# A change to a kernel

A Trainium2 kernel in raw Bass. Each change is traced through the code before it is run; then its result is given, and at the end why.

## The inputs

From the reference program:

~~~python
D_MODEL = 1024
BATCH = 1
SEQ = 256
DEPTH = 2
CHUNK = 64
N_A = DEPTH // 2
N_B = DEPTH - N_A
N_DENSE = (DEPTH + 1) // 2
N_MOE = DEPTH // 2
CONV_WIDTH = 31
HEAD_DIM = 64
N_HEADS = D_MODEL // HEAD_DIM
N_KV_HEADS = 4
GROUP = N_HEADS // N_KV_HEADS
WINDOW_CHUNKS = 2
NUM_BUCKETS = 32
MAX_DISTANCE = 128
D_FF = 2816
N_EXPERTS = 8
TOP_K = 2
D_FF_EXPERT = 3584
EPS = 1e-6
kernel_name = "yoco_conformer_swa_sink_moe"
_drawn_inputs = setup_inputs
def setup_inputs(seed: int = 0) -> dict:
    key = jax.random.key(seed)
    ks = jax.random.split(key, 32)
    f32 = jnp.float32
    def nrm(k, shape, fan_in):
        return jax.random.normal(k, shape, f32) * (fan_in ** -0.5)
    def gain(k, shape):
        return jnp.ones(shape, f32) + 0.01 * jax.random.normal(k, shape, f32)
    def small(k, shape, scale=0.01):
        return scale * jax.random.normal(k, shape, f32)
    D = D_MODEL
    return {
        "x": jax.random.normal(ks[0], (BATCH, SEQ, D), f32),
        "norm_mix_g": gain(ks[1], (DEPTH, D)),
        "norm_ffn_g": gain(ks[2], (DEPTH, D)),
        "conv_pw1_w": nrm(ks[3], (N_A, D, 2 * D), D),
        "conv_pw1_b": small(ks[4], (N_A, 2 * D)),
        "conv_dw_w": nrm(ks[5], (N_A, CONV_WIDTH, D), CONV_WIDTH),
        "conv_dw_b": small(ks[6], (N_A, D)),
        "conv_ln_g": gain(ks[7], (N_A, D)),
        "conv_ln_b": small(ks[8], (N_A, D)),
        "conv_pw2_w": nrm(ks[9], (N_A, D, D), D),
        "conv_pw2_b": small(ks[10], (N_A, D)),
        "kv_norm_g": gain(ks[11], (D,)),
        "w_k": nrm(ks[12], (D, N_KV_HEADS * HEAD_DIM), D),
        "w_v": nrm(ks[13], (D, N_KV_HEADS * HEAD_DIM), D),
        "w_q": nrm(ks[14], (N_B, D, N_HEADS * HEAD_DIM), D),
        "attn_sinks": small(ks[15], (N_B, N_HEADS), 0.5),
        "w_o": nrm(ks[16], (N_B, N_HEADS * HEAD_DIM, D), N_HEADS * HEAD_DIM),
        "rel_bias": small(ks[17], (NUM_BUCKETS, N_HEADS), 0.5),
        "ffd_w_gate": nrm(ks[18], (N_DENSE, D, D_FF), D),
        "ffd_w_up": nrm(ks[19], (N_DENSE, D, D_FF), D),
        "ffd_w_down": nrm(ks[20], (N_DENSE, D_FF, D), D_FF),
        "moe_router_w": nrm(ks[21], (N_MOE, D, N_EXPERTS), D),
        "moe_router_b": small(ks[22], (N_MOE, N_EXPERTS)),
        "moe_w_gate": nrm(ks[23], (N_MOE, N_EXPERTS, D, D_FF_EXPERT), D),
        "moe_w_up": nrm(ks[24], (N_MOE, N_EXPERTS, D, D_FF_EXPERT), D),
        "moe_w_down": nrm(ks[25], (N_MOE, N_EXPERTS, D_FF_EXPERT, D), D_FF_EXPERT),
        "final_norm_g": gain(ks[26], (D,)),
    }
def setup_inputs(seed=0):
    import zlib
    import numpy as np
    out = dict(_drawn_inputs(seed))
    spreads = {}
    factors = {'kv_norm_g': 8.0,
     'attn_sinks': 64.0,
     'final_norm_g': 31.468,
     'conv_ln_b': 2.895,
     'moe_router_b': 8.0}
    for name, (base, spread) in spreads.items():
        noise = np.random.default_rng([zlib.crc32(name.encode()), seed]).standard_normal(out[name].shape)
        drawn = base * np.exp(spread * noise) if base else spread * noise
        out[name] = __import__('jax').numpy.asarray(drawn.astype(out[name].dtype))
    for name, factor in factors.items():
        out[name] = (out[name] * factor).astype(out[name].dtype)
    return out
~~~

## The kernel

This version passes the check below. Parts that the changes do not touch are left out, as marked.

~~~python
import math
from contextlib import ExitStack
import numpy as np
import concourse.bass as bass
from concourse import mybir
P = 128
S = 256
D = 1024
TT = S // P
DC = D // P
HALF = 512
CONV = 31
# ... lines 13 to 20 left out
E, F_EXP = 8, 3584
EB = F_EXP // HALF
# ... lines 23 to 51 left out
def spread(ap, dim, n):
    shape = list(ap.shape)
    shape[dim] = n
    return ap.broadcast_to(shape)
# ... lines 56 to 76 left out
def trunk(nc, x, norm_mix_g, norm_ffn_g, conv_pw1_w, conv_pw1_b, conv_dw_w, conv_dw_b, conv_ln_g,
# ... lines 78 to 81 left out
    with ctx:
        def sb(name, shape, dt=F32):
            return ctx.enter_context(nc.sbuf_tensor(name, shape, dt))
        def sem(name):
            return ctx.enter_context(nc.semaphore(name))
# ... lines 87 to 89 left out
        both = sb("both", [P, 2 * CHUNK + 2 * DC * S], F32R)
        ath = sb("ath", [P, 4, P], F32R)
        atl = sb("atl", [P, 4, P], F32R)
        hnl = sb("hnl", [P, TT, D], F32R)
        yh = sb("yh", [P, D], F32R)
        yl = sb("yl", [P, D], F32R)
# ... lines 96 to 98 left out
        xg_rows = sb("xg_rows", [P, D])
# ... lines 100 to 103 left out
        gB = sb("gB", [P, D])
        rw = sb("rw", [P, DC, E])
        nsinks = sb("nsinks", [P, HEADS])
        X = sb("X", [P, TT, D])
        R1 = sb("R1", [P, 2048])
        R2 = sb("R2", [P, DC * (S + CONV - 1)])
        R3 = sb("R3", [P, 3136])
        ident = sb("ident", [P, P])
        ones = sb("ones", [P, P])
        cv = sb("cv", [P, CV_ROWS])
        sinks = sb("sinks", [P, HEADS])
        rb = sb("rb", [P, E])
        ss = sb("ss", [P, 5, TT])
        ms = sb("ms", [P, 5, TT])
        rstd = sb("rstd", [P, 5, TT])
# ... lines 119 to 131 left out
        PB = [ctx.enter_context(nc.psum_tensor(f"bank{b}", [P, HALF], F32)) for b in range(8)]
        scratch = nc.dram_tensor("bias_scratch", [HEADS, CHUNK, DELTAS], F32).ap()
        token_rows = nc.dram_tensor("token_rows", [S + P, D], F32).ap()
        sum_rows = nc.dram_tensor("sum_rows", [S + P, D], F32).ap()
# ... lines 136 to 140 left out
        dw = R3[:, 2816:3072].rearrange("p (k w) -> p k w", k=DC)
        rows = R3[:, 0:1024]
        pw2_bias = R3[:, 0:1024]
        cvrows = R3[0:CV_ROWS, 1024:1152]
        sig = R3[:, 1024:1536].rearrange("p (b s) -> p b s", b=2)
        vA = R3[:, 1536:1536 + DVE_CHUNKS * S].rearrange("p (k s) -> p k s", k=DVE_CHUNKS)
        vB = R1[:, 0:PE_CHUNKS * S].rearrange("p (k s) -> p k s", k=PE_CHUNKS)
        taps = prob[:, :, :, :, :].rearrange("p b t h k -> p (b t h) k")
        x_unit = prob[:, :, :, :, :].rearrange("p b t h k -> p (b t h k)")[:, 0:TT * D].rearrange("p (t d) -> p t d", t=TT)
        ln_std = R1[:, 1024:1280]
        ln_rstd = R1[:, 1280:1536]
        diag = R3[:, 2560:2816].rearrange("p (t c) -> p t c", t=TT)
        onehot = R3[0:BUCKETS, 1152:1152 + DELTAS]
        relb = R3[0:BUCKETS, 1344:1344 + HEADS]
# ... lines 155 to 159 left out
        fsil = R3[:, 0:1024].rearrange("p (b c) -> p b c", b=2)
        fact = R3[:, 1024:2048].rearrange("p (b j s) -> p b j s", b=2, j=2)
        frest = R2[:, 0:2048].rearrange("p (b a c s) -> p b a c s", b=2, a=2, c=2)
        QT = R2[:, 0:2048].rearrange("p (k s) -> p k s", k=DC)
        KT = R3[:, 0:CHUNK + KV_HEADS * S]
        KTg = KT[:, CHUNK:].rearrange("p (j a s) -> p j a s", j=2, a=2)
        VB = R3[:, 1088:2112].rearrange("p (c d) -> p c d", c=4)
        probT = R1[:, :].rearrange("p (b t h q) -> p b t h q", b=2, t=TT, h=GROUP)
        softm = small[:, 0:192].rearrange("p (g v t h) -> p g v t h", g=KV_HEADS, v=6, t=TT)
        xgh = both[:, 2 * CHUNK + 2 * D:2 * CHUNK + 3 * D].rearrange("p (k s) -> p k s", k=DC)
        xgl = both[:, 2 * CHUNK + 3 * D:2 * CHUNK + 4 * D].rearrange("p (k s) -> p k s", k=DC)
        hn = prob[:, :, :, :, :].rearrange("p b t h k -> p b (t h k)")
# ... lines 172 to 177 stand in the diff
        gF = R2[:, 0:1024]
        y_rows = R2[:, 1024:2048]
        def col(a, n=TT * E):
            return small[:, a:a + n]
        def by_tile(a):
            return col(a).rearrange("p (t e) -> p t e", t=TT)
        logit, best, first, second = by_tile(0), by_tile(16), by_tile(32), by_tile(48)
        bestf, mask, rankm, comb = by_tile(64), by_tile(80), by_tile(96), by_tile(112)
        gap, gexp, g1, g2 = col(128, 2), col(130, 2), col(132, 2), col(134, 2)
        over, cum, wide, extra = col(136, 8), col(144, 8), col(152, 8), col(160, 4)
        tabf = col(200, 36)
        best_i = tab[:, 40:56].bitcast(U32).rearrange("p (t e) -> p t e", t=TT)
# ... lines 190 to 236 left out
        dve = sem("dve_chain")
# ... lines 238 to 246 left out
        biased = sem("biased")
        nmax_ready = sem("nmax_ready")
        exp_done = sem("exp_done")
        rden_ready = sem("rden_ready")
        prob_ready = sem("prob_ready")
        pT_done = sem("pT_done")
        pT_act = sem("pT_act")
        pv_done = sem("pv_done")
        o_ready = sem("o_ready")
        hn_ready = sem("hn_ready")
        hnh_ready = sem("hnh_ready")
        hnl_ready = sem("hnl_ready")
        hrT_done = sem("hrT_done")
# ... lines 260 to 265 stand in the diff
        rank_done = sem("rank_done")
        table_ready = sem("table_ready")
        slots_ready = sem("slots_ready")
        rows_done = sem("rows_done")
        rows_ready = sem("rows_ready")
        gathered = sem("gathered")
        xgh_ready = sem("xgh_ready")
        xgl_ready = sem("xgl_ready")
        gains_ready = sem("gains_ready")
        gate_step = sem("gate_step")
        cols_ready = sem("cols_ready")
        slot_count = sem("slot_count")
        row_step = sem("row_step")
# ... lines 279 to 352 left out
        def _(sp):
# ... lines 354 to 363 left out
            for j in range(4):
                load(U_PW1 + 2 * j, pw1[:, :, 256 * j:256 * j + 256], 8)
                load(U_PW1 + 2 * j + 1, pw1[:, :, D + 256 * j:D + 256 * j + 256], 8)
# ... lines 367 to 395 left out
            def load_pass(i, e):
                for u, (kind, b, part) in enumerate(expert_units()):
# ... lines 398 to 402 left out
                    else:
                        dst = slot(n).rearrange("p (k f) -> p k f", k=4)
                        src = (mg if kind == "g" else mu)[bass.ds(e, 1), :, 4 * part:4 * part + 4,
                                                          HALF * b:HALF * (b + 1)]
                    sp.dma_start(dst, src.rearrange("e p k f -> p (e k) f")).then_inc(slot_in[n % RING], 16)
            load_pass(0, 0)
            with sp.Fori(1, E) as e:
                load_pass(e, e)
            sp.wait_ge(table_ready, 1)
            passes = sp.value_load(tab[0:1, 32:33], min_val=E, max_val=MAX_PASSES)
            with sp.If(passes > E):
                with sp.Fori(E, passes) as i:
                    e = sp.value_load(tab[0:1, bass.ds(i, 1)], min_val=0, max_val=E - 1)
                    load_pass(i, e)
            sp.wait_ge(logits_done, TT)
            sp.dma_start(gF, spread(final_norm_g.rearrange("(a d) -> a d", a=1), 0, P)).then_inc(gf_in, 16)
            for t in range(TT):
                for half in range(2):
                    cols = slice(half * HALF, (half + 1) * HALF)
                    sp.wait_ge(final_ready, 2 * t + half + 1)
                    sp.dma_start(out[0, t * P:(t + 1) * P, cols], X[:, t, cols]).then_inc(stored, 16)
            sp.wait_ge(stored, 16 * 2 * TT)
        @block.gpsimd
        def _(pool):
            pool.memset(ident[:, :], 0.0).then_inc(consts, 1)
            pool.memset(ones[:, :], 1.0 / D).then_inc(consts, 1)
# ... lines 429 to 432 left out
            pool.affine_select(out=ident[:, :], in_=ident[:, :], compare_op=ALU.not_equal, fill=1.0, base=0,
                               pattern=[[-1, P]], channel_multiplier=1).then_inc(consts, 1)
            def root(n, t):
                pool.wait_ge(ms_ready, TT * n + t + 1)
                pool.tensor_tensor(rstd[:, n, t:t + 1], ms[:, n, t:t + 1], mhalf[:, t:t + 1],
# ... lines 438 to 441 left out
            pool.dma_start(pw2_bias, spread(conv_pw2_b, 0, P)).then_inc(pw2b_in, 16)
            pool.dma_start(sinks[:, :], spread(attn_sinks, 0, P)).then_inc(late_in, 16)
            pool.dma_start(rb[:, :], spread(moe_router_b, 0, P)).then_inc(late_in, 16)
            pool.dma_start(rw[:, :, :], moe_router_w[0].rearrange("(k p) e -> p k e", p=P)).then_inc(router_in, 16)
            pool.dma_start(gB[:, :], spread(norm_ffn_g[1:2, :], 0, P)).then_inc(router_in, 16)
            pool.wait_ge(bias_row, 1)
            pool.dma_start(scratch, spread(small[0:HEADS, 0:DELTAS].rearrange("h (a d) -> h a d", a=1), 1, CHUNK))\
# ... lines 449 to 452 left out
            pool.memset(ones[:, :], 1.0).then_inc(consts, 1)
# ... lines 454 to 456 left out
            pool.iota(iota_i, pattern=[[1, S]], base=0, channel_multiplier=0).then_inc(consts, 1)
            pool.iota(slot_i[:, :], pattern=[[-P, 2]], base=0, channel_multiplier=1).then_inc(slot_count, 1)
            pool.memset(tri, 1.0).then_inc(consts, 1)
            pool.wait_ge(consts, 9)
            pool.affine_select(out=tri, in_=tri, compare_op=ALU.is_gt, fill=0.0, base=0,
# ... lines 462 to 478 left out
            for g in range(KV_HEADS):
                pool.wait_ge(rden_ready, g + 1)
                for t in range(TT):
                    pool.tensor_tensor(prob[:, g % 2, t], prob[:, g % 2, t],
                                       spread(softm[:, g, 5, t, :].rearrange("p (h a) -> p h a", a=1), 2, BAND),
                                       ALU.mult).then_inc(prob_ready, 1)
# ... lines 485 to 487 left out
                    cut_bias(g + 2)
            for t in range(TT):
                pool.wait_ge(x_upd, B_X + 2 * (t + 1))
                pool.tensor_tensor(hn[:, t, :], X[:, t, :], gB[:, :], ALU.mult).then_inc(hn_ready, 1)
                root(3, t)
            pool.wait_ge(gains_ready, 1)
            for t in range(TT):
                pool.tensor_scalar(first[:, t, :], first[:, t, :], g1[:, t:t + 1], None, ALU.mult)
                ins = pool.tensor_scalar(second[:, t, :], second[:, t, :], g2[:, t:t + 1], None, ALU.mult)
            ins.then_inc(gate_step, 1)
            pool.wait_ge(gate_step, 1)
            pool.tensor_tensor(comb, first, second, ALU.add).then_inc(gate_step, 1)
# ... lines 500 to 506 stand in the diff
            for t, part in enumerate((0, 1, 0)):
                pool.dma_start(token_rows[t * P:(t + 1) * P, :], hn[:, part, :]).then_inc(tokens_out, 16)
            for t, part in enumerate((0, 1, 0)):
                pool.dma_start(sum_rows[t * P:(t + 1) * P, :], X[:, part, :]).then_inc(sums_begun, 16)
            pool.wait_ge(tokens_out, 48)
            pool.wait_ge(sums_begun, 48)
            pool.wait_ge(table_ready, 1)
            final = pool.value_load(tab[0:1, 33:34], min_val=E - 1, max_val=MAX_PASSES - 1)
            with pool.Fori(0, final) as i:
                pool.wait_ge(idx_ready, i + 1)
                pool.tensor_tensor(row_seen[:, 0:1], spare_row[:, :], spare_row[:, :], ALU.add)
                pool.tensor_copy(row_now[:, :], row_next[:, :]).then_inc(idx_moved, 1)
                pool.wait_ge(idx_ready, i + 2)
                pool.tensor_tensor(row_seen[:, 1:2], spare_row[:, :], spare_row[:, :], ALU.add)
# ... lines 521 to 524 left out
                pool.tensor_tensor(row_seen[:, 2:3], spare_row[:, :], spare_row[:, :], ALU.add)
                pool.indirect_dma_start(out=sum_rows[:, :],
                                        out_offset=bass.IndirectOffsetOnAxis(ap=row_now[:, 0:1], axis=0),
                                        in_=y_rows[:, :], in_offset=None, compute_op=ALU.add).then_inc(y_added, 16)
# ... lines 529 to 534 left out
        def _(sa):
# ... lines 536 to 544 left out
            def norm_square(n, t, junk):
# ... lines 546 to 549 left out
                sa.activation(junk[:, t * D:(t + 1) * D], X[:, t, :], ACT.Square,
# ... lines 551 to 559 left out
            for t in range(TT):
                sa.wait_ge(rstd_ready, t + 1)
                sa.mul(x_unit[:, t, 0:HALF], X[:, t, 0:HALF], rstd[:, 0, t:t + 1]).then_inc(unit_high, 1)
# ... lines 563 to 565 left out
            def make_taps(some):
                for m, (c, w) in some:
                    if m >= DIAGS:
                        sa.wait_ge(tap_used, m - DIAGS + 1)
                    sa.mul(taps[:, m % DIAGS, :], ident[:, :], dw[:, c, w:w + 1]).then_inc(tap_act, 1)
# ... lines 571 to 611 left out
            def high_parts(n, later=0):
                for h in range(2):
# ... lines 614 to 617 left out
                    sa.copy(wh[:, place(n, h), :], ring_half(n, h)).then_inc(wh_ready, 1)
# ... lines 619 to 622 left out
            def fact_high(i):
# ... lines 624 to 626 left out
                sa.copy(fact_parts(i)[0], fact[:, i % 2]).then_inc(facth_ready, 1)
# ... lines 628 to 631 left out
            for i in range(FB):
# ... lines 633 to 635 left out
                for c in range(2):
                    sa.copy(frest[:, i % 2, 0, c, :], PB[4 + c][:, S:]).then_inc(frest_ready, 1)
# ... lines 638 to 641 left out
                for c in range(2):
                    sa.copy(frest[:, i % 2, 1, c, :], PB[6 + c][:, S:]).then_inc(frest_ready, 1)
# ... lines 644 to 659 left out
            for a in range(2):
                sa.copy(KTg[64 * a:64 * a + 64, :, 1, :],
                        PB[0][64:128, :].rearrange("p (j s) -> p j s", j=2)).then_inc(k_evicted, 1)
            sa.wait_ge(v_evicted, 3)
            sa.copy(VB[:, 1:4:2, :], PB[1][:, :].rearrange("p (c d) -> p c d", c=2)).then_inc(v_evicted, 1)
# ... lines 665 to 676 left out
            def probs_T(g):
                for t in range(TT):
                    sa.wait_ge(pT_done, TT * g + t + 1)
                    sa.copy(probT[:, g % 2, t], PB[own_bank(g) + t][:, :]).then_inc(pT_act, 1)
# ... lines 681 to 697 left out
            high_parts(U_O + 3)
            high_parts(expert_at["g", 0, 0])
            def router_in_T(t):
                sa.wait_ge(hrT_done, t + 1)
                sa.copy(tokens(hrT[:, 0:4, :], t), PB[4 + 2 * t][:, :].rearrange("p (k s) -> p k s", k=4))\
                    .then_inc(hrT_act, 1)
            def token_high(t):
                sa.wait_ge(hn_ready, t + 1)
                sa.wait_ge(rstd_ready, 3 * TT + t + 1)
                sa.mul(hnh[:, t, :], hn[:, t, :], rstd[:, 3, t:t + 1]).then_inc(hnh_ready, 1)
            norm_square(3, 0, R1)
            router_in_T(0)
# ... lines 710 to 717 stand in the diff
                for half in range(2):
                    sa.wait_ge(rows_done, half + 1)
                    sa.copy(xg_rows[:, half * HALF:(half + 1) * HALF], PB[5 + half][:, :]).then_inc(rows_ready, 1)
            def take_xg(i):
                for q in range(2):
                    sa.wait_ge(gathered, 2 * i + q + 1)
                    sa.copy(xgh[:, 4 * q:4 * q + 4, :], PB[5 + q][:, :].rearrange("p (k s) -> p k s", k=4))\
                        .then_inc(xgh_ready, 1)
            def split_high(i, kind, b):
                for part in range(2):
                    high_parts(expert_at[kind, b, part], i)
            def silu(i, b):
                product_done(sa, expert_at["g", b, 1], i)
                sa.activation(act, PB[0][:, :], ACT.Silu).then_inc(sil_ready, 1)
            def act_high(i, b):
                sa.wait_ge(actT_done, i * EB + (b + 1))
                sa.copy(ath[:, :, :], PB[2][:, :].rearrange("p (j s) -> p j s", j=4)).then_inc(ath_ready, 1)
            def expert_pass(i, last):
# ... lines 736 to 742 left out
                sa.copy(gate_now[:, :], slot_sums[:, 2:3]).then_inc(gate_moved, 1)
                if last:
                    sa.wait_ge(place_done, 1)
                    sa.copy(placeT[:, :], PB[7][:, 0:S]).then_inc(place_ready, 1)
# ... lines 747 to 760 left out
                for half in range(2):
                    cols = slice(half * HALF, (half + 1) * HALF)
                    if last:
                        sa.mul(yh[:, cols], PB[3 + half][:, :], gate_now[:, 0:1]).then_inc(y_high, 1)
                    else:
                        sa.mul(y_rows[:, cols], PB[3 + half][:, :], gate_now[:, 0:1]).then_inc(y_ready, 1)
# ... lines 767 to 772 left out
            passes = sa.value_load(tab[0:1, 32:33], min_val=E, max_val=MAX_PASSES)
            final = sa.value_load(tab[0:1, 33:34], min_val=E - 1, max_val=MAX_PASSES - 1)
# ... lines 775 to 778 left out
            for t in range(TT):
                sa.wait_ge(x_final, t + 1)
                sa.activation(R1[:, t * D:(t + 1) * D], X[:, t, :], ACT.Square,
                              accum_out=ss[:, 4, t:t + 1]).then_inc(squares, 1)
        @block.tensor
        def _(pe):
# ... lines 785 to 788 left out
            def keep_busy(bank, n):
                for _ in range(n):
                    pe.matmul(PB[bank][:, 0:P], ident[:, :], ident[:, :], start=True, stop=True)
            pe.wait_ge(consts, 6)
            keep_busy(1, 16)
            for t in range(TT):
                for half, made in enumerate((unit_high, unit_low)):
                    pe.wait_ge(made, t + 1)
                    for k in range(4 * half, 4 * half + 4):
                        mm = pe.transpose(xT_bank(k)[:, t * P:(t + 1) * P], x_unit[:, t, k * P:(k + 1) * P], ident[:, :])
                        if t == TT - 1 and k % 2:
                            mm.then_inc(xT_done, 1)
                if t == 0:
                    pe.wait_ge(params_in, 16 * 7)
                    pe.transpose(PB[0][:, 0:CV_ROWS], cvrows, ident[0:CV_ROWS, 0:CV_ROWS]).then_inc(cv_T, 1)
# ... lines 804 to 813 left out
            def params_T():
                pe.wait_ge(taps_in, 32)
                for c in range(DC):
                    mm = pe.transpose(PB[3][:, 32 * c:32 * c + CONV], rows[32:32 + CONV, c * P:(c + 1) * P],
                                      ident[32:32 + CONV, 32:32 + CONV])
# ... lines 819 to 840 left out
            def add_to_mean(chunks):
                for c in chunks:
# ... lines 843 to 846 left out
                    mm = pe.matmul(PB[7][:, 0:S], ones[:, :], v_chunk(c), start=(c == 0), stop=(c == DC - 1))
# ... lines 848 to 860 left out
            keep_busy(1, 10)
            for t in range(TT):
                for c in range(DC):
                    pe.wait_ge(sq_ready, 2 * t + (1 if c < DVE_CHUNKS else 2))
                    mm = pe.matmul(PB[3 - t][:, 0:P], ones[:, :], tokens(sq[:, c, :], t), start=(c == 0),
                                   stop=(c == DC - 1))
                mm.then_inc(var_done, 1)
            keep_busy(1, 10)
            for t in range(TT):
                for k in range(DC):
# ... lines 871 to 874 left out
                    for half in range(2):
                        mm = pe.matmul(x_bank(t, half)[:, :], tokens(sq[:, k, :], t),
                                       w[:, k % 2, half * HALF:(half + 1) * HALF], start=(k == 0),
# ... lines 878 to 882 left out
            keep_busy(7, 10)
# ... lines 884 to 887 left out
            def parts(n, h, cols):
                return wh[:, place(n, h), cols], wl[:, place(n, h), cols]
            def column_product(n, banks, act_parts, ready):
                for h in range(2):
                    split_done(pe, n, h)
                    for q in range(4):
                        k = 4 * h + q
                        ready(k)
                        for c in range(2):
                            mm = three_passes(banks(c), parts(n, h, slice(q * S + c * P, q * S + (c + 1) * P)),
# ... lines 898 to 900 left out
            def row_product(n, banks, act_parts, first, last):
# ... lines 902 to 904 left out
                for h, t in order:
                    if t == 0:
                        split_done(pe, n, h)
                    for half in range(2):
                        mm = three_passes(banks(t, half)[:, :],
                                          [a[:, h, t * P:(t + 1) * P] for a in act_parts],
                                          parts(n, h, slice(half * HALF, (half + 1) * HALF)),
                                          first and h == 0, last and h == 1)
# ... lines 913 to 916 left out
            def wide_product(n, banks, ready):
                for h in range(2):
                    split_done(pe, n, h)
                    for q in range(4):
                        k = 4 * h + q
                        ready(k)
                        for c in range(2):
                            wide, narrow = parts(n, h, slice(q * S + c * P, q * S + (c + 1) * P))
# ... lines 925 to 954 left out
            for t in range(TT):
                for k in range(DC):
                    if t == 0 and k % 4 == 0:
                        split_done(pe, U_KV + 1, k // 4)
                    mm = three_passes(PB[1][:, t * S:(t + 1) * S], (tokens(hTh[:, k, :], t), tokens(hTl[:, k, :], t)),
                                      parts(U_KV + 1, k // 4, slice(k % 4 * S, (k % 4 + 1) * S)),
# ... lines 961 to 988 left out
            def values(g):
                for t in range(TT):
                    pe.wait_ge(prob_ready, TT * g + t + 1)
                    for r in range(GROUP):
                        mm = pe.transpose(PB[own_bank(g) + t][:, r * P:(r + 1) * P], prob[:, g % 2, t, r, :], ident[:, :])
# ... lines 994 to 1021 left out
            scores(3)
            out_product(0)
            out_product(1)
            values(2)
            values(3)
            out_product(2)
            out_product(3)
            for t in range(TT):
                pe.wait_ge(x_upd, B_X + 2 * (t + 1))
                for k in range(DC):
                    mm = pe.transpose(PB[4 + 2 * t + k // 4][:, k % 4 * P:(k % 4 + 1) * P], X[:, t, k * P:(k + 1) * P],
                                      ident[:, :])
                mm.then_inc(hrT_done, 1)
# ... lines 1035 to 1059 stand in the diff
                                           part[:, t, half * HALF:(half + 1) * HALF],
                                           start=(t == 0 and n == 0), stop=(t == 1 and n == 1))
                    mm.then_inc(rows_done, 1)
            def slot_rows(i):
                pe.wait_ge(slots_ready, i + 1)
                pe.wait_ge(cols_ready, i + 1)
                for t in range(TT):
                    mm = pe.matmul(PB[7][:, 0:3], pick[:, t, :].bitcast(F32), token_cols[:, t, :], start=(t == 0),
                                   stop=(t == TT - 1))
                mm.then_inc(idx_done, 1)
            def gather_T(i, begun):
                for q in range(2):
                    begun(q)
                    for k in range(4):
                        ch = (4 * q + k) * P
                        mm = pe.transpose(PB[5 + q][:, k * P:(k + 1) * P], xg_rows[:, ch:ch + P], ident[:, :])
                    mm.then_inc(gathered, 1)
            def expert_in(i, kind, b):
# ... lines 1078 to 1080 left out
                for part in range(2):
# ... lines 1082 to 1084 left out
                    for h in range(2):
                        split_done(pe, n, h, i)
                        for q in range(2):
                            k = 4 * part + 2 * h + q
                            mm = three_passes(bank[:, :], (xgh[:, k, :], xgl[:, k, :]),
                                              parts(n, h, slice(q * HALF, (q + 1) * HALF)), k == 0, k == DC - 1)
                        mm.then_inc(halves_used, 1)
            def expert_out(i, b, parts_of=range(2)):
                if b < EB - 1:
                    pe.wait_ge(atl_ready, i * EB + (b + 1))
                for part in parts_of:
                    n = expert_at["d", b, part]
                    for h in range(2):
                        split_done(pe, n, h, i)
                        j = 2 * part + h
                        if b == EB - 1 and j == 0:
                            halves = [slice(half * HALF, (half + 1) * HALF) for half in range(2)]
# ... lines 1102 to 1111 left out
                        for half in range(2):
                            mm = three_passes(PB[3 + half][:, :], (ath[:, j, :], atl[:, j, :]),
                                              parts(n, h, slice(half * HALF, (half + 1) * HALF)),
                                              b == 0 and j == 0, b == EB - 1 and j == 3)
                        mm.then_inc(halves_used, 1)
            def transpose_act(i, b):
                pe.wait_ge(act_ready, i * EB + (b + 1))
                for j in range(4):
                    mm = pe.transpose(PB[2][:, j * P:(j + 1) * P], act[:, j * P:(j + 1) * P], ident[:, :])
                mm.then_inc(actT_done, 1)
            def combine(t, banks):
                for n, (part, made) in enumerate(((yh, y_high), (yl, y_low))):
                    for half in range(2):
                        if t == 0:
                            pe.wait_ge(made, half + 1)
                        mm = pe.matmul(PB[banks[half]][:, :], placeT[:, t * P:(t + 1) * P],
                                       part[:, half * HALF:(half + 1) * HALF], start=(n == 0), stop=(n == 1))
                        if n == 1:
                            mm.then_inc(o_done, 1)
            def expert_pass(i, last):
                if last:
                    for t in range(TT):
                        mm = pe.transpose(PB[7][:, t * P:(t + 1) * P], pick[:, t, :].bitcast(F32), ident[:, :])
# ... lines 1135 to 1140 left out
                        slot_rows(i + 1)
                    expert_out(i, b - 1)
                transpose_act(i, EB - 1)
                if not last:
                    pe.wait_ge(rows_in, 16 * i + 16)
                    gather_T(i + 1, lambda q: None)
                expert_out(i, EB - 1)
                if not last:
                    expert_in(i + 1, "g", 0)
                    expert_in(i + 1, "u", 0)
                    pe.wait_ge(y_ready, 2 * i + 2)
                else:
                    pe.wait_ge(place_ready, 1)
# ... lines 1154 to 1160 stand in the diff
            expert_in(0, "g", 0)
            expert_in(0, "u", 0)
            pe.wait_ge(table_ready, 1)
            passes = pe.value_load(tab[0:1, 32:33], min_val=E, max_val=MAX_PASSES)
            final = pe.value_load(tab[0:1, 33:34], min_val=E - 1, max_val=MAX_PASSES - 1)
            with pe.Fori(0, final) as i:
                expert_pass(i, False)
            with pe.Fori(final, passes) as i:
                expert_pass(i, True)
            assert used[0] == U_FFD
        @block.vector
        def _(ve):
            chain = [0]
            def link(ins):
                chain[0] += 1
                ins.then_inc(dve, 1)
                ve.wait_ge(dve, chain[0])
            def mean_square(n, t):
                ve.wait_ge(squares, TT * n + t + 1)
                ve.tensor_scalar(ms[:, n, t:t + 1], ss[:, n, t:t + 1], 1.0 / D, EPS, ALU.mult, ALU.add)\
# ... lines 1181 to 1183 left out
            def scale_diag(n, t):
                root_done(n, t)
                ve.tensor_scalar(diag[:, t, :], ident[:, :], rstd[:, n, t:t + 1], None, ALU.mult)\
                    .then_inc(diag_ready, 1)
            def norm_out(n, dst, gain):
                for k in (2, 3, 6, 7):
                    ve.wait_ge(xT_done, 4 * n + k // 2 + 1)
                    ve.tensor_scalar(dst[:, k, :], xT_bank(k), cv[:, gain + k:gain + k + 1], None, ALU.mult)\
                        .then_inc(hT_dve, 1)
            def add_mix(n, t):
# ... lines 1194 to 1197 left out
                for half in range(2):
                    xs = X[:, t, half * HALF:(half + 1) * HALF]
                    ve.tensor_tensor(xs, x_bank(t, half)[:, :], xs, ALU.add).then_inc(x_upd, 1)
            def unit_rows(t):
                root_done(0, t)
                ve.tensor_scalar(x_unit[:, t, HALF:], X[:, t, HALF:], rstd[:, 0, t:t + 1], None, ALU.mult)\
# ... lines 1204 to 1219 left out
            for t in range(TT):
                ve.tensor_tensor(X[:, t, :], X[:, t, :], pw2_bias, ALU.add).then_inc(x_biased, 1)
            ve.wait_ge(cv_ready, 2)
            def glu(c):
                ve.wait_ge(sig_ready, c + 1)
                ve.scalar_tensor_tensor(out=upad[:, c, CONV - 1:], in0=PB[c // 2 % 2][:, (c % 2) * S:(c % 2 + 1) * S],
                                        scalar=cv[:, CV_PW1B + c:CV_PW1B + c + 1], in1=sig[:, c % 2, :],
                                        op0=ALU.add, op1=ALU.mult).then_inc(glu_ready, 1)
            def conv_tap(c, w):
                v = v_chunk(c)
                if w == 0:
                    ins = ve.tensor_scalar(v, upad[:, c, 0:S], dw[:, c, 0:1], cv[:, CV_DWB + c:CV_DWB + c + 1],
                                           ALU.mult, ALU.add)
                else:
                    ins = ve.scalar_tensor_tensor(out=v, in0=upad[:, c, w:w + S], scalar=dw[:, c, w:w + 1], in1=v,
                                                  op0=ALU.mult, op1=ALU.add)
# ... lines 1236 to 1241 left out
            for m, (c, w) in enumerate(vector_taps()):
# ... lines 1243 to 1253 left out
                else:
                    ins.then_inc(dve, 1)
                    chain[0] += 1
                    tap_at[c] = chain[0]
            ve.wait_ge(mean_done, 1)
            for t in range(TT):
                mean = tokens(PB[7], t).rearrange("p (a s) -> p a s", a=1)
                ve.tensor_tensor(tokens(vA, t), tokens(vA, t), spread(mean, 1, DVE_CHUNKS), ALU.subtract)\
                    .then_inc(vc_ready, 1)
                ve.tensor_tensor(tokens(vB, t), tokens(vB, t), spread(mean, 1, PE_CHUNKS), ALU.subtract)\
                    .then_inc(vc_ready, 1)
            for t in range(TT):
                ve.wait_ge(std_ready, t + 1)
                link(ve.reciprocal(tokens(ln_rstd, t), tokens(ln_std, t)))
                r = tokens(ln_rstd, t).rearrange("p (a s) -> p a s", a=1)
                ve.wait_ge(vc_ready, 2 * t + 2)
                ve.tensor_tensor(tokens(vA, t), tokens(vA, t), spread(r, 1, DVE_CHUNKS), ALU.mult)\
                    .then_inc(vn_ready, 1)
                ve.tensor_tensor(tokens(vB, t), tokens(vB, t), spread(r, 1, PE_CHUNKS), ALU.mult)\
                    .then_inc(vn_ready, 1)
            def low_parts(n, later=0):
                for h in range(2):
                    ve.wait_ge(wh_ready, later * PASS_HALVES + (half_no(n, h) + 1))
                    ve.tensor_tensor(wl[:, place(n, h), :], ring_half(n, h), wh[:, place(n, h), :].bitcast(F32),
                                     ALU.subtract).then_inc(wl_ready, 1)
            norm_parts = [0]
            def norm_low(high_part, low_part, gain):
                for k in range(DC):
# ... lines 1282 to 1284 left out
                    ve.scalar_tensor_tensor(out=low_part[:, k, :], in0=xT_bank(k), scalar=cv[:, gain + k:gain + k + 1],
                                            in1=high_part[:, k, :].bitcast(F32), op0=ALU.mult,
                                            op1=ALU.subtract).then_inc(h_low, 1)
            ve.wait_ge(router_in, 32)
            ve.tensor_tensor(rw[:, :, :], rw[:, :, :],
                             spread(cv[:, CV_FFN1:CV_FFN1 + DC].rearrange("p (k a) -> p k a", a=1), 2, E),
                             ALU.mult).then_inc(rwg_ready, 1)
            ve.wait_ge(late_in, 32)
            ve.tensor_scalar(nsinks[:, :], sinks[:, :], -1.0, None, ALU.mult).then_inc(nsinks_ready, 1)
# ... lines 1294 to 1301 left out
            for i in range(FB):
                product_done(ve, dense_at["g", i])
                for c in range(2):
                    ve.wait_ge(frest_ready, 4 * i + c + 1)
                    ins = ve.tensor_tensor(fsil[:, i % 2, c * S:(c + 1) * S], PB[4 + c][:, 0:S], frest[:, i % 2, 0, c, :],
                                           ALU.add)
# ... lines 1308 to 1310 left out
                for c in range(2):
                    ve.wait_ge(frest_ready, 4 * i + 2 + c + 1)
                    link(ve.tensor_tensor(fact[:, i % 2, c, :], PB[6 + c][:, 0:S], frest[:, i % 2, 1, c, :], ALU.add))
                ve.wait_ge(fsil_ready, i + 1)
                ve.tensor_tensor(fact[:, i % 2].rearrange("p j s -> p (j s)"),
                                 fact[:, i % 2].rearrange("p j s -> p (j s)"), fsil[:, i % 2, :],
                                 ALU.mult).then_inc(fact_ready, 1)
# ... lines 1318 to 1320 left out
                ve.tensor_tensor(fact_parts(i)[1], fact[:, i % 2], fact_parts(i)[0].bitcast(F32), ALU.subtract)\
# ... lines 1322 to 1332 left out
            for k in range(DC):
                if k % 2 == 0:
                    ve.wait_ge(q_high, k + 2)
                ve.scalar_tensor_tensor(out=ql[:, k, :], in0=xT_bank(k), scalar=cv[:, CV_MIX1 + k:CV_MIX1 + k + 1],
                                        in1=qh[:, k, :].bitcast(F32), op0=ALU.mult, op1=ALU.subtract)\
# ... lines 1338 to 1353 left out
            link(ve.tensor_copy(slot_no[:, :], slot_i[:, :]))
            link(ve.tensor_scalar(spare_row[:, :], slot_no[:, 0:1], float(S), None, ALU.add))
            link(ve.memset(token_cols[:, :, 1:2], 1.0))
            for t in range(TT):
                link(ve.tensor_scalar(token_cols[:, t, 0:1], slot_no[:, 0:1], float(t * P - S), None, ALU.add))
            link(ve.tensor_scalar(slot_no[:, 1:2], slot_no[:, 0:1], -1.0, None, ALU.mult))
            link(ve.tensor_copy(iota, iota_i))
            link(ve.memset(tabf, 0.0))
            link(ve.tensor_copy(tabf[:, 0:E], iota[:, 0:E]))
            link(ve.memset(tabf[:, 16 + E:16 + MAX_PASSES], float(P)))
            def softmax_front(g):
# ... lines 1365 to 1369 left out
                for r in range(2):
                    ve.tensor_tensor(prob[:, g % 2, :, r::2, :],
                                     PB[own_bank(g) + r][:, :].rearrange("p (t h k) -> p t h k", t=TT, h=2),
                                     bias[:, g % 2, :, r::2, :], ALU.add).then_inc(biased, 1)
                ve.wait_ge(biased, 2 * g + 2)
                link(ve.tensor_reduce(softm[:, g, 0], prob[:, g % 2], AX.X, ALU.max))
                nsk = spread(nsinks[:, GROUP * g:GROUP * g + GROUP].rearrange("p (a h) -> p a h", a=1), 1, TT)
                sk = spread(sinks[:, GROUP * g:GROUP * g + GROUP].rearrange("p (a h) -> p a h", a=1), 1, TT)
                ve.scalar_tensor_tensor(out=softm[:, g, 1], in0=softm[:, g, 0], scalar=-1.0, in1=nsk, op0=ALU.mult,
                                        op1=ALU.min).then_inc(nmax_ready, 1)
                ve.wait_ge(nmax_ready, 2 * g + 1)
                ve.tensor_tensor(softm[:, g, 2], softm[:, g, 1], sk, ALU.add).then_inc(nmax_ready, 1)
            def softmax_sum(g):
                ve.wait_ge(exp_done, g + 1)
                link(ve.tensor_tensor(softm[:, g, 3], softm[:, g, 3], softm[:, g, 4], ALU.add))
                ve.reciprocal(softm[:, g, 5], softm[:, g, 3]).then_inc(rden_ready, 1)
            def heads_out(g):
# ... lines 1387 to 1392 left out
                ve.tensor_tensor(lo, o, hi.bitcast(F32), ALU.subtract).then_inc(o_ready, 1)
# ... lines 1394 to 1403 left out
            softmax_front(3)
            softmax_sum(2)
            softmax_sum(3)
            heads_out(2)
            low_parts(U_O + 2)
            heads_out(3)
            low_parts(U_O + 3)
            low_parts(expert_at["g", 0, 0])
            add_mix(3, 0)
            mean_square(3, 0)
            add_mix(3, 1)
            def router_in_T(t):
# ... lines 1416 to 1454 stand in the diff
            ve.tensor_tensor(g2, gexp, g1, ALU.mult).then_inc(gains_ready, 1)
            ve.wait_ge(counts_done, 1)
            def slots(i):
                e = ve.value_load(tab[0:1, bass.ds(i, 1)], min_val=0, max_val=E - 1)
                r0 = ve.value_load(tab[0:1, bass.ds(i + 16, 1)], min_val=0, max_val=P)
                for t in range(TT):
                    ins = ve.tensor_scalar(pick[:, t, :], iota[:, bass.ds(r0, P)], rankm[:, t, bass.ds(e, 1)], None,
                                           ALU.is_equal)
                ins.then_inc(slots_ready, 1)
                ve.tensor_copy(token_cols[:, :, 2:3], comb[:, :, bass.ds(e, 1)]).then_inc(cols_ready, 1)
            def take_rows(i):
                ve.wait_ge(idx_done, i + 1)
                ve.tensor_copy(slot_sums[:, 0:3], PB[7][:, 0:3]).then_inc(row_step, 1)
                ve.wait_ge(row_step, 2 * i + 1)
                ve.scalar_tensor_tensor(out=slot_sums[:, 3:4], in0=slot_sums[:, 1:2], scalar=slot_no[:, 1:2],
                                        in1=slot_sums[:, 0:1], op0=ALU.mult, op1=ALU.add).then_inc(row_step, 1)
                ve.wait_ge(row_step, 2 * i + 2)
                ve.tensor_tensor(row_next[:, :], slot_sums[:, 3:4], spare_row[:, :], ALU.add).then_inc(idx_ready, 1)
            def take_xg(i):
                for q in range(2):
                    ve.wait_ge(xgh_ready, 2 * i + q + 1)
                    ve.tensor_tensor(xgl[:, 4 * q:4 * q + 4, :], PB[5 + q][:, :].rearrange("p (k s) -> p k s", k=4),
                                     xgh[:, 4 * q:4 * q + 4, :].bitcast(F32), ALU.subtract).then_inc(xgl_ready, 1)
# ... lines 1478 to 1480 left out
            link(ve.tensor_scalar(over, PB[3][:, 0:E], float(P), None, ALU.is_gt))
            link(ve.tensor_tensor_scan(cum, ones[:, 0:E], over, 0.0, ALU.mult, ALU.add))
            link(ve.tensor_tensor(wide, over, iota[:, 0:E], ALU.mult))
            for j in range(MAX_PASSES - E):
                link(ve.scalar_tensor_tensor(out=best[:, 0, :], in0=cum, scalar=float(j + 1), in1=wide,
                                             op0=ALU.is_equal, op1=ALU.mult, accum_out=tabf[:, E + j:E + j + 1]))
            link(ve.tensor_scalar(tabf[:, 32:33], cum[:, E - 1:E], float(E), None, ALU.add))
            link(ve.tensor_scalar(tabf[:, 33:34], cum[:, E - 1:E], float(E - 1), None, ALU.add))
# ... lines 1489 to 1495 left out
            passes = ve.value_load(tab[0:1, 32:33], min_val=E, max_val=MAX_PASSES)
            def act_low(i, b):
                ve.wait_ge(ath_ready, i * EB + (b + 1))
                ve.tensor_tensor(atl[:, :, :], PB[2][:, :].rearrange("p (j s) -> p j s", j=4),
                                 ath[:, :, :].bitcast(F32), ALU.subtract).then_inc(atl_ready, 1)
            def gate_up(i, b):
                ve.wait_ge(sil_ready, i * EB + (b + 1))
                product_done(ve, expert_at["u", b, 1], i)
                ve.tensor_tensor(act, PB[1][:, :], act, ALU.mult).then_inc(act_ready, 1)
            def add_share(t, banks):
                ve.wait_ge(x_back[t], 16)
                for half in range(2):
                    ve.wait_ge(o_done, 2 * t + half + 1)
                    xs = X[:, t, half * HALF:(half + 1) * HALF]
                    ve.tensor_tensor(xs, PB[banks[half]][:, :], xs, ALU.add).then_inc(o_added, 1)
            def expert_pass(i, last):
# ... lines 1512 to 1537 left out
                else:
                    for half in range(2):
                        cols = slice(half * HALF, (half + 1) * HALF)
                        ve.wait_ge(y_high, half + 1)
                        ve.scalar_tensor_tensor(out=yl[:, cols], in0=PB[3 + half][:, :], scalar=gate_now[:, 0:1],
                                                in1=yh[:, cols].bitcast(F32), op0=ALU.mult,
                                                op1=ALU.subtract).then_inc(y_low, 1)
# ... lines 1545 to 1548 left out
            final = ve.value_load(tab[0:1, 33:34], min_val=E - 1, max_val=MAX_PASSES - 1)
# ... lines 1550 to 1555 left out
            def final_scale(t, half):
                cols = slice(half * HALF, (half + 1) * HALF)
                root_done(4, t)
                ve.scalar_tensor_tensor(out=X[:, t, cols], in0=X[:, t, cols], scalar=rstd[:, 4, t:t + 1],
                                        in1=gF[:, cols], op0=ALU.mult, op1=ALU.mult).then_inc(final_ready, 1)
# ... lines 1561 to 1571 left out
    half, exact = BUCKETS // 2, BUCKETS // 4
# ... lines 1573 to 1582 left out
def kernel(**inputs):
# ... lines 1584 to 1590 left out
    out = nc.dram_tensor("out", (1, S, D), F32, kind="ExternalOutput").ap()
# ... lines 1592 to 1594 left out
~~~

## The check

Each version is built for the chip and then run in the instruction-level simulator with its race detector on. The run must end, and the outputs must be finite and agree with the reference within bounds. A version can fail by a data race, a semaphore race, a deadlock, NaN or inf, wrong values, a read of memory that it has not written, or a refusal by the build. The simulator fills memory that was never written with NaN and refuses most reads of bytes that still belong to an earlier tile. The race detector takes semaphore waits and drains, with what follows from them, as order. Queue order serves between TensorE's matmuls and transposes, except in the row-tile case below; on another engine it does not order a compute instruction's write after an earlier compute instruction's read, whatever the distance. It also counts as data races, when nothing orders them, two engines on one PSUM bank and 32-partition quadrant, reads included; two matmuls from different row tiles of one tiling mode into one bank and quadrant; and two Pool instructions in which different Q7 cores both read or both write the same 16 partitions, the cores being counted from each operand's start partition. A wait on an engine's compute instruction covers its earlier compute instructions. Most reads of SBUF or PSUM bytes last written under another tensor's name are refused, padding included.

## Change 1, to the kernel above

~~~diff
--- before.py
+++ after.py
@@ -172,6 +172,7 @@
         hnh = both[:, CHUNK:CHUNK + TT * D].rearrange("p (t d) -> p t d", t=TT)
         hrT = R2[:, 0:2048].rearrange("p (k s) -> p k s", k=DC)
         act = R3[:, 0:512]
+        by_expert = R3[0:E, 512:768].rearrange("e (t s) -> e t s", t=TT)
         iota = R3[:, 2816:3072]
         tri = R3[:, 2368:2496]
         iota_i = R3[:, 2112:2368].bitcast(I32)
@@ -260,6 +261,8 @@
         hrT_act = sem("hrT_act")
         hrT_dve = sem("hrT_dve")
         logits_done = sem("logits_done")
+        by_expert_done = sem("by_expert_done")
+        by_expert_out = sem("by_expert_out")
         dgap = sem("gap_ready")
         egap = sem("gap_exp")
         mask_ready = sem("mask_ready")
@@ -500,7 +503,7 @@
             pool.wait_ge(gate_step, 2)
             pool.tensor_copy(token_cols[:, :, 2:3], comb[:, :, 0:1]).then_inc(cols_ready, 1)
             pool.wait_ge(hnh_ready, TT)
-            pool.wait_ge(hnl_ready, TT)
+            pool.wait_ge(hnl_ready, TT + 1)
             for t in range(TT):
                 pool.tensor_scalar(hn[:, t, :], hn[:, t, :], rstd[:, 3, t:t + 1], None, ALU.mult).then_inc(hn_scaled, 1)
             pool.wait_ge(hn_scaled, TT)
@@ -710,8 +713,12 @@
             norm_square(3, 1, R1)
             router_in_T(1)
             token_high(0)
+            sa.wait_ge(by_expert_done, 1)
+            sa.copy(by_expert[:, 0, :], PB[0][0:E, 0:P]).then_inc(by_expert_out, 1)
+            token_high(1)
+            sa.wait_ge(by_expert_done, 2)
+            sa.copy(by_expert[:, 1, :], PB[1][0:E, 0:P]).then_inc(by_expert_out, 1)
             high_parts(expert_at["g", 0, 1])
-            token_high(1)
             sa.wait_ge(dgap, 1)
             sa.activation(gexp, gap, ACT.Exp).then_inc(egap, 1)
             def take_rows():
@@ -1035,25 +1042,32 @@
                 if t == 0:
                     keep_busy(0, 3)
             pe.wait_ge(rwg_ready, 1)
+            def logits(t):
+                pe.wait_ge(by_expert_out, t + 1)
+                pe.transpose(PB[2][:, t * E:(t + 1) * E], by_expert[:, t, :], ident[0:E, 0:E]).then_inc(logits_done, 1)
             for t in range(TT):
                 pe.wait_ge(hrT_act, t + 1)
                 pe.wait_ge(hrT_dve, t + 1)
                 for k in range(DC):
-                    mm = pe.matmul(PB[t][:, 0:E], hrT[:, k, t * P:(t + 1) * P], rw[:, k, :],
+                    mm = pe.matmul(PB[t][0:E, 0:P], rw[:, k, :], hrT[:, k, t * P:(t + 1) * P],
                                    start=(k == 0), stop=(k == DC - 1))
-                mm.then_inc(logits_done, 1)
-            keep_busy(3, 11)
+                mm.then_inc(by_expert_done, 1)
+            keep_busy(3, 2)
+            logits(0)
+            logits(1)
+            keep_busy(3, 8)
             pe.wait_ge(mask_ready, 1)
             pe.wait_ge(consts, 10)
-            pe.matmul(PB[2][:, 0:E], tri, mask[:, 0, :], start=True, stop=True)
-            pe.matmul(PB[2][:, E:2 * E], tri, mask[:, 1, :], start=True, stop=False)
-            pe.matmul(PB[2][:, E:2 * E], ones[:, :], mask[:, 0, :], start=False, stop=True).then_inc(rank_done, 1)
+            pe.matmul(PB[1][:, 0:E], tri, mask[:, 0, :], start=True, stop=True)
+            pe.matmul(PB[1][:, E:2 * E], tri, mask[:, 1, :], start=True, stop=False)
+            pe.matmul(PB[1][:, E:2 * E], ones[:, :], mask[:, 0, :], start=False, stop=True).then_inc(rank_done, 1)
             pe.matmul(PB[3][:, 0:E], ones[:, :], mask[:, 0, :], start=True, stop=False)
             pe.matmul(PB[3][:, 0:E], ones[:, :], mask[:, 1, :], start=False, stop=True).then_inc(counts_done, 1)
             keep_busy(7, 4)
             def gather_first():
                 pe.wait_ge(slots_ready, 1)
                 for half in range(2):
+                    pe.wait_ge(hnl_ready, TT + half)
                     for t in range(TT):
                         for n, part in enumerate((hnh, hnl)):
                             mm = pe.matmul(PB[5 + half][:, :], pick[:, t, :],
@@ -1154,7 +1168,6 @@
                     combine(0, (5, 6))
                     combine(1, (0, 1))
             pe.wait_ge(hnh_ready, TT)
-            pe.wait_ge(hnl_ready, TT)
             gather_first()
             gather_T(0, lambda q: pe.wait_ge(rows_ready, q + 1))
             slot_rows(0)
@@ -1416,39 +1429,43 @@
                 ve.wait_ge(hrT_done, t + 1)
                 ve.tensor_copy(tokens(hrT[:, 4:8, :], t), PB[5 + 2 * t][:, :].rearrange("p (k s) -> p k s", k=4))\
                     .then_inc(hrT_dve, 1)
-            def token_low(t):
+            def token_low(t, cols=slice(0, D)):
                 ve.wait_ge(hnh_ready, t + 1)
-                ve.scalar_tensor_tensor(out=hnl[:, t, :], in0=hn[:, t, :], scalar=rstd[:, 3, t:t + 1],
-                                        in1=hnh[:, t, :].bitcast(F32), op0=ALU.mult,
-                                        op1=ALU.subtract).then_inc(hnl_ready, 1)
-            def choose(t):
+                return ve.scalar_tensor_tensor(out=hnl[:, t, cols], in0=hn[:, t, cols], scalar=rstd[:, 3, t:t + 1],
+                                               in1=hnh[:, t, cols].bitcast(F32), op0=ALU.mult, op1=ALU.subtract)
+            def both_tiles(op):
+                op(0).then_inc(dve, 1)
+                chain[0] += 1
+                link(op(1))
+            def scaled_logits(t):
                 root_done(3, t)
                 ve.wait_ge(logits_done, t + 1)
-                link(ve.scalar_tensor_tensor(out=logit[:, t, :], in0=PB[t][:, 0:E], scalar=rstd[:, 3, t:t + 1],
-                                             in1=rb[:, :], op0=ALU.mult, op1=ALU.add))
-                link(ve.max(best[:, t, :], logit[:, t, :]))
-                link(ve.max_index(best_i[:, t, :], best[:, t, :], logit[:, t, :]))
-                link(ve.tensor_copy(bestf[:, t, :], best_i[:, t, :]))
-                link(ve.tensor_scalar(first[:, t, :], iota[:, 0:E], bestf[:, t, 0:1], None, ALU.is_equal))
-                link(ve.tensor_scalar(second[:, t, :], iota[:, 0:E], bestf[:, t, 1:2], None, ALU.is_equal))
+                return ve.scalar_tensor_tensor(out=logit[:, t, :], in0=PB[2][:, t * E:(t + 1) * E],
+                                               scalar=rstd[:, 3, t:t + 1], in1=rb[:, :], op0=ALU.mult, op1=ALU.add)
             router_in_T(0)
             mean_square(3, 1)
             router_in_T(1)
-            token_low(0)
-            choose(0)
-            choose(1)
+            token_low(0).then_inc(hnl_ready, 1)
+            both_tiles(scaled_logits)
+            both_tiles(lambda t: ve.max(best[:, t, :], logit[:, t, :]))
+            both_tiles(lambda t: ve.max_index(best_i[:, t, :], best[:, t, :], logit[:, t, :]))
+            link(ve.tensor_copy(bestf, best_i))
+            names = spread(iota[:, 0:E].rearrange("p (a e) -> p a e", a=1), 1, TT)
+            both_tiles(lambda n: ve.tensor_tensor((first, second)[n], names, spread(bestf[:, :, n:n + 1], 2, E),
+                                                  ALU.is_equal))
             ve.tensor_tensor(mask, first, second, ALU.add).then_inc(mask_ready, 1)
             ve.tensor_tensor(gap.rearrange("p (t a) -> p t a", a=1), best[:, :, 1:2], best[:, :, 0:1], ALU.subtract)\
                 .then_inc(dgap, 1)
-            token_low(1)
+            token_low(1, slice(0, HALF)).then_inc(hnl_ready, 1)
             ve.wait_ge(mask_ready, 1)
             ve.wait_ge(rank_done, 1)
-            link(ve.scalar_tensor_tensor(out=rankm, in0=PB[2][:, 0:2 * E].rearrange("p (t e) -> p t e", t=TT),
+            link(ve.scalar_tensor_tensor(out=rankm, in0=PB[1][:, 0:2 * E].rearrange("p (t e) -> p t e", t=TT),
                                          scalar=1.0, in1=mask, op0=ALU.add, op1=ALU.mult))
             link(ve.tensor_scalar(rankm, rankm, -1.0, None, ALU.add))
             for t in range(TT):
                 ins = ve.tensor_scalar(pick[:, t, :], iota[:, 0:P], rankm[:, t, 0:1], None, ALU.is_equal)
             ins.then_inc(slots_ready, 1)
+            token_low(1, slice(HALF, D)).then_inc(hnl_ready, 1)
             ve.wait_ge(egap, 1)
             link(ve.tensor_scalar(g2, gexp, 1.0, None, ALU.add))
             link(ve.reciprocal(g1, g2))
~~~

### Trace

1. Hunks in order.
 - Alias: `by_expert = R3[0:E, 512:768]`, 8 partitions, viewed as two tiles of 128 columns.
 - Semaphores: `by_expert_done` and `by_expert_out` are added.
 - Pool: the wait before the `hn` rescale becomes `hnl_ready` >= TT + 1 = 3.
 - ScalarE: two copies, PB[0] and PB[1] to `by_expert`. `token_high(1)` moves ahead of `high_parts(expert_at["g", 0, 1])`.
 - TensorE: the router product is turned round to [8, 128] in PB[0] and PB[1]. Two transposes go to PB[2] columns 0:8 and 8:16 with `logits_done`. The rank matmuls move from PB[2] to PB[1], and `gather_first` waits per half.
 - TensorE: the blanket `hnl_ready` wait goes.
 - VectorE: `choose` becomes paired operations, logits are read from PB[2], and `token_low(1)` is cut into two column halves.

2. Alias bytes. Does `by_expert` land on live data? `act` is columns 0:512, `VB` starts at 1088, `tri` at 2368 and `iota` at 2816. `KT` covers 0:1088 and so does overlap. Its last printed consumer group is `scores(3)`, earlier on TensorE. The first write into `by_expert` follows `sa.wait_ge(by_expert_done, 1)`, on a later TensorE instruction, and that wait covers the earlier ones. The tensor name is still R3. Other aliases may sit in omitted lines, and nothing is concluded from those.

3. The turned product. `pe.matmul(PB[t][0:E, 0:P], rw[:, k, :], hrT[:, k, ...])` takes a stationary operand [128, 8] and a moving operand [128, 128], and gives [8, 128], which matches the slice. For t=0 and k=0, start is true; k=7 stops and increments `by_expert_done` to 1. For t=1 the bank is PB[1] and the count becomes 2. While ScalarE reads PB[0] after count 1, TensorE is writing PB[1], then PB[3] through `keep_busy(3, 2)`. Banks differ, so these accesses do not meet.

4. ScalarE order. `token_high(0)`, wait for done 1, copy tile 0 (`by_expert_out` = 1), `token_high(1)`, wait for done 2, copy tile 1 (= 2). Could this lock? Done 2 needs `hrT_act` 2 and `hrT_dve` 2, and both `router_in_T` calls come earlier on their engines. `token_high(1)` needs `hn_ready` 2 and the root for tile 1, which Pool makes from `mean_square(3, 1)`, itself ahead of VectorE's first logits wait. There is no cycle.

5. The transposes. `by_expert[:, t, :]` is [8, 128] and `ident[0:E, 0:E]` is [8, 8], so the output is [128, 8], float32 in PSUM. Both have their 8 input rows at partition 0, so one row tile serves both. They write all four quadrants of PB[2].

6. `hnl_ready` counts. The increments are `token_low(0)` (1), the first half of tile 1 (2) and the second half (3), all from VectorE. `gather_first` waits for 2 at half 0, reading columns 0:512 of both tiles, and for 3 at half 1. Pool waits for 3 before overwriting `hn`. The removed blanket wait is thus replaced for each consumer. The second half comes after `slots_ready`, which TensorE needs first, so no wait is circular here.

7. PB[2], read by VectorE. Question: while `scaled_logits(0)` reads PB[2], can TensorE be writing it? TensorE issues `logits(0)`, `logits(1)`. Each carries its own increment: `pe.transpose(PB[2][:, t * E:(t + 1) * E], ...).then_inc(logits_done, 1)`. VectorE runs `op(0)` after `ve.wait_ge(logits_done, t + 1)`, which is 1 at t=0. That wait covers only the transpose into columns 0:8.

8. Forward direction: does any other VectorE wait before `op(0)` imply that `logits(1)` has finished? The preceding ones are `hrT_done` 2, `hnh_ready` 1 in `token_low(0)`, and `root_done(3, 0)`, which by its name and arguments concerns tile 0's rstd. None depends on `by_expert_out` 2 or on the second transpose.

9. Reverse direction: does `logits(1)` wait for the read? Its only wait is `pe.wait_ge(by_expert_out, t + 1)`, value 2. That comes from ScalarE after `token_high(1)` and `by_expert_done` 2. The ancestry reaches VectorE at `mean_square(3, 1)` and `router_in_T(1)`, among others, all issued before the logits read. Nothing downstream of `op(0)` feeds it; the `dve` increment of `op(0)` is waited on only by VectorE in the printed lines.

10. The columns are disjoint (0:8 against 8:16), yet the bank and all four quadrants are the same. The Trainium skill's PSUM page says a TensorE write and a VectorE access to one bank and quadrant collide whichever addresses they touch, and that the guard must go by bank and quadrant. The former code used PB[t], so tile 0's read and tile 1's matmuls had different banks; that separation is gone. Steps 8 and 9 leave the pair unordered in both directions.

11. Remaining VectorE work. `both_tiles` increments `dve` after op(0), bumps the count, then links op(1), so every next stage waits for both tiles. For `max`, `max_index` and the comparisons this covers both inputs. `names` is [128, 2, 8], and `bestf[:, :, n:n + 1]` spread on dim 2 has the same shape; n=0 gives `first`, n=1 gives `second`.

12. The rank banks. PB[1] receives rank matmuls after `mask_ready`, which follows both `logits_done` values, hence both ScalarE copies. VectorE reads PB[1] after `rank_done` 1, posted by the last matmul into that bank. The groups at columns 0:8 and 8:16 run one after the other, and start in the second clears only bits of a group already closed. This use of a shared bank has one signal for the whole bank, unlike PB[2].

13. Weighing. Space, shapes, counts and lock order close on the printed lines. The one fault is the unordered pair on PB[2]: VectorE's tile 0 read against TensorE's tile 1 transpose. Values would probably survive in a simulator, since the columns are disjoint, so a race report is expected rather than a wrong number. The missing order does not depend on the schedule. The forecast is a PSUM bank data race.

Verdict before the run: it fails with a data race (chance of passing: 9 in 100).

### Result

The version failed with a data race.

~~~text
PsumBankConflict: PSUM bank conflict (core 0): DVE READ(bank2) and the earlier PE WRITE(bank2) both use PSUM bank 2, partitions 0-31, and nothing orders them: the earlier instruction is PE instruction #1881 and engine DVE is only synchronized with PE instructions through #1880.
Prior Instruction I-4896 :  PE Matmult wait:S[by_expert_out]>=2 out=[dt.float32@bank2_set+8:[[512, 128], [1, 8]]] in=[dt.float32@ident_set:[[128, 8], [1, 8]], dt.float32@R3_set+640:[[3136, 8], [1, 128]]] start_tensor_calc=True stop_tensor_calc=True is_transpose=True tile_size=(32, 128) tile_position=(0, 0)  update:S[logits_done]++1
Current Instruction I-7630 : DVE TensorScalarPtr wait:S[logits_done]>=1 out=[dt.float32@small_set:[[236, 128], [1, 8]]] in=[dt.float32@bank2_set:[[512, 128], [1, 8]], dt.float32@rstd_set+6:[[10, 128], [1, 1]], dt.float32@rb_set:[[8, 128], [1, 8]]] op0=AluOpType.mult reverse0=False op1=AluOpType.add reverse1=False apply_transpose=False is_tensor_scalar_addr=False is_scalar_tensor_tensor=True is_tensor_tensor_scan=False negate_second_output=False  update:S[dve_chain]++1
~~~

## Trying a fix

Steps 7 to 10 found this fault. I-7630 waits for logits_done>=1, hence DVE is synchronized through PE #1880; the bank 2 writer is #1881, I-4896, gated by by_expert_out>=2. The read must wait for both transposes, so count TT is needed.

~~~diff
--- before.py
+++ after.py
@@ -1440,5 +1440,5 @@
             def scaled_logits(t):
                 root_done(3, t)
-                ve.wait_ge(logits_done, t + 1)
+                ve.wait_ge(logits_done, TT)
                 return ve.scalar_tensor_tensor(out=logit[:, t, :], in0=PB[2][:, t * E:(t + 1) * E],
                                                scalar=rstd[:, 3, t:t + 1], in1=rb[:, :], op0=ALU.mult, op1=ALU.add)
~~~

At count 2 both transposes into PB[2] have finished before either tile is read, which closes the bank conflict. The longer wait could only lock if by_expert_out 2 needed later VectorE work; its printed ancestors, mean_square(3, 1) and router_in_T(1) among them, come earlier. The rank matmuls use PB[1] after mask_ready. The remaining risk is a second fault hidden behind this one, in an alias or bank use in left-out lines. Chance of passing: 88 in 100.

The patched version passed the check.

The run confirms that waiting for both transposes orders the PB[2] accesses; the patched version was not run on a chip. The patch cures the fault. It gives up VectorE's reading tile 0's logits while tile 1's transpose is pending. "The read must wait for both transposes" is too wide: with both in PB[2] the second transpose could instead wait for tile 0's read, and separate banks would also serve, if `keep_busy` stays off a bank being read.

## Why change 1 failed

The deciding rule is that two engines may not use one PSUM bank and 32-partition quadrant unordered, even at disjoint columns. It comes from the check and from the Trainium skill's PSUM page. Before the change, tile 0's read and tile 1's matmuls had separate banks, through `PB[t]`.

A chip would be harmed if the two accesses overlapped in time: that page measures TensorE writes against VectorE reads in one bank and quadrant raising `PSUM_COLLISION` with mostly wrong read data.

The trace in hindsight. Steps 7 to 10 decided it. Two lists are short. Step 2 names only `KT` as overlapping columns 512:768, although the printed aliases `rows`, `pw2_bias` and `fsil`, each on `R3[:, 0:1024]`, overlap them too; their printed uses come earlier in each engine's program, and the patched version keeps `by_expert` where it is. Step 8 says "The preceding ones are `hrT_done` 2, `hnh_ready` 1 in `token_low(0)`, and `root_done(3, 0)`"; `mean_square(3, 1)` also waits for `squares` >= 2*3+1+1 = 8. ScalarE's `norm_square(3, 1, R1)` precedes both `by_expert_done` waits, so the conclusion holds. Step 8 read `root_done` by name, its body being left out; step 2 leaned on the unprinted body of `scores(3)`. The patched version keeps the other parts of change 1, and no other fault is reported there.

To carry over. When results from separate TensorE instructions are packed into one PSUM bank, check that every instruction writing that bank and quadrant is ordered against each read on another engine: either the reader's wait covers the write, or the write waits for the read. This holds even where the reader needs only the first result's columns.
